# A change to a kernel

A Trainium2 kernel in raw Bass. Each change is traced through the code before it is run; then its result is given, and at the end why.

## The inputs

From the reference program:

~~~python
D_MODEL = 2048
BATCH = 1
SEQ = 2048
DEPTH = 1
CHUNK = 64
MEM_TOKENS = 256
MIX_WIDTH = D_MODEL
A_HEAD_DIM = 64
A_WIDTH = MIX_WIDTH // 2
A_HEADS = A_WIDTH // A_HEAD_DIM
A_KV_HEADS = max(1, A_HEADS // 8)
A_GROUP = A_HEADS // A_KV_HEADS
A_KV_WIDTH = A_KV_HEADS * A_HEAD_DIM
WINDOW = 128
WINDOW_CHUNKS = WINDOW // CHUNK
A_KEYS = WINDOW_CHUNKS * CHUNK
CONV_WIDTH = MIX_WIDTH // 4
CONV_TAPS = 3
MEM_HEADS = 4
MEM_WIDTH = MIX_WIDTH - A_WIDTH - CONV_WIDTH
MEM_HEAD_DIM = MEM_WIDTH // MEM_HEADS
N_BUCKETS = 32
MAX_DISTANCE = WINDOW
EPS = 1e-6
SPLIT_SIZES = (A_WIDTH, A_KV_WIDTH, A_KV_WIDTH, A_WIDTH,
               CONV_WIDTH, CONV_WIDTH, CONV_WIDTH, CONV_WIDTH,
               MEM_WIDTH, MEM_WIDTH)
IN_WIDTH = sum(SPLIT_SIZES)
kernel_name = "hymba_style_swa_sink_shortconv_memxattn_layer"
_drawn_inputs = setup_inputs
def setup_inputs(seed: int = 0) -> dict:
    key = jax.random.key(seed)
    ks = jax.random.split(key, 16)
    f32 = jnp.float32
    x = jax.random.normal(ks[0], (BATCH, SEQ, D_MODEL), f32)
    mem = jax.random.normal(ks[1], (BATCH, MEM_TOKENS, D_MODEL), f32)
    ln_gain = 1.0 + 0.02 * jax.random.normal(ks[2], (DEPTH, D_MODEL), f32)
    w_in = jax.random.normal(ks[3], (DEPTH, D_MODEL, IN_WIDTH), f32) * D_MODEL ** -0.5
    q_norm_a = 1.0 + 0.02 * jax.random.normal(ks[4], (DEPTH, A_HEAD_DIM), f32)
    k_norm_a = 1.0 + 0.02 * jax.random.normal(ks[5], (DEPTH, A_HEAD_DIM), f32)
    sinks = 0.5 * jax.random.normal(ks[6], (DEPTH, A_HEADS), f32)
    conv_w = jax.random.normal(ks[7], (DEPTH, CONV_TAPS, CONV_WIDTH), f32) * CONV_TAPS ** -0.5
    mem_ln_gain = 1.0 + 0.02 * jax.random.normal(ks[8], (DEPTH, D_MODEL), f32)
    w_mem_kv = jax.random.normal(ks[9], (DEPTH, D_MODEL, 2 * MEM_WIDTH), f32) * D_MODEL ** -0.5
    q_norm_m = 1.0 + 0.02 * jax.random.normal(ks[10], (DEPTH, MEM_HEAD_DIM), f32)
    k_norm_m = 1.0 + 0.02 * jax.random.normal(ks[11], (DEPTH, MEM_HEAD_DIM), f32)
    w_out = jax.random.normal(ks[12], (DEPTH, MIX_WIDTH, D_MODEL), f32) * MIX_WIDTH ** -0.5
    rel_bias = 0.5 * jax.random.normal(ks[13], (N_BUCKETS, A_HEADS), f32)
    return {"x": x, "mem": mem, "ln_gain": ln_gain, "w_in": w_in,
            "q_norm_a": q_norm_a, "k_norm_a": k_norm_a, "sinks": sinks, "conv_w": conv_w,
            "mem_ln_gain": mem_ln_gain, "w_mem_kv": w_mem_kv, "q_norm_m": q_norm_m,
            "k_norm_m": k_norm_m, "w_out": w_out, "rel_bias": rel_bias}
def setup_inputs(seed=0):
    import zlib
    import numpy as np
    out = dict(_drawn_inputs(seed))
    spreads = {}
    factors = {'ln_gain': 4.698,
     'q_norm_a': 57.51,
     'k_norm_a': 49.679,
     'sinks': 8.0,
     'mem_ln_gain': 41.3,
     'q_norm_m': 40.006,
     'k_norm_m': 40.375,
     'rel_bias': 8.0}
    for name, (base, spread) in spreads.items():
        noise = np.random.default_rng([zlib.crc32(name.encode()), seed]).standard_normal(out[name].shape)
        drawn = base * np.exp(spread * noise) if base else spread * noise
        out[name] = __import__('jax').numpy.asarray(drawn.astype(out[name].dtype))
    for name, factor in factors.items():
        out[name] = (out[name] * factor).astype(out[name].dtype)
    return out
~~~

## The kernel

This version passes the check below. Parts that the changes do not touch are left out, as marked.

~~~python
import math
from contextlib import ExitStack
import numpy as np
import concourse.bass as bass
from concourse import mybir
F32 = mybir.dt.float32
F32R = mybir.dt.float32r
ALU = mybir.AluOpType
ACT = mybir.ActivationFunctionType
AX = mybir.AxisListType
P = 128
D = 2048
# ... lines 13 to 18 left out
EPS = 1e-6
BUCKETS, MAX_DISTANCE = 32, 128
MASKED = -1e30
TOK = 512
GROUPS = SEQ // TOK
KT = D // P
TT = TOK // P
# ... lines 26 to 49 left out
RSQRT_AT = {FLOW0: (0, 0), FLOW0 + 11: (1, 0), FLOW0 + 12: (1, 1),
# ... lines 51 to 58 left out
MOVE_AT = {s + 6: u for s, u in SCORES_AT.items()}
SPLIT_AT = {s + 2: u for s, u in SCORES_AT.items() if u >= 8}
VALUES_AT = {s + 3: u for s, u in SCORES_AT.items()}
CONV_AT = {FLOW0 + 35 + b: b for b in range(4)}
LAST_SLOT = {}
_s = 0
# ... lines 65 to 73 stand in the diff
PRODUCTS = (("A11", "B11"), ("S2", "T2"), ("A12", "B21"), ("S3", "T3"), ("S1", "T1"), ("A22", "T4"),
            ("S4", "B22"))
T_ROW = {"T1": 0, "T3": 1, "T4": 2, "T2": 3}
OPENS = (0, 1, 4)
HALF_K = KT // 2
PRODUCT_SLOTS = 4
PAIR_SLOTS = len(PRODUCTS) * PRODUCT_SLOTS
PAIRS = 4
# ... lines 82 to 102 left out
def bucket_one_hot():
    rel = np.arange(REL) - (KEYS - 1)
    half, exact = BUCKETS // 2, BUCKETS // 4
# ... lines 106 to 111 left out
def program(nc, x, mem, ln_gain, w_in, q_norm_a, k_norm_a, sinks, conv_w, mem_ln_gain, w_mem_kv,
            q_norm_m, k_norm_m, w_out, rel_bias, one_hot, bias_rows, mixed_rows, w_sums, out):
    x, mem, out = x[0], mem[0], out[0]
    w_in, w_mem_kv, w_out = w_in[0], w_mem_kv[0], w_out[0]
    ctx = ExitStack()
    with ctx:
        def sb(name, shape, dt=F32):
            return ctx.enter_context(nc.sbuf_tensor(name, shape, dt))
        def bank(name, shape):
            return ctx.enter_context(nc.psum_tensor(name, shape, F32))
        def sem(name):
            return ctx.enter_context(nc.semaphore(name))
# ... lines 124 to 140 left out
        stage = sb("stage", [P, TT, 512])
# ... lines 142 to 148 left out
        mem_v = sb("mem_v", [P, 2, 512])
        x_far = nc.alloc_sbuf_tensor_at("x_far", [P, D], F32, offset=vals_at)
        x_bufs = (xt, xt, x_far, xt)
        p1 = xt[:, :].rearrange("p (t c) -> p t c", t=TT)
        u2 = nc.alloc_sbuf_tensor_at("u2", [P, TT, 512], F32, offset=vals_at)
# ... lines 154 to 159 stand in the diff
        probs_t = sb("probs_t", [P, 2, 4, P])
        a_hi = nc.alloc_sbuf_tensor_at("a_hi", [P, 4, 512], F32R, offset=ring_at)
        a_lo = nc.alloc_sbuf_tensor_at("a_lo", [P, 4, 512], F32R, offset=ring_at + 4 * 512 * 4)
        ident = sb("ident", [P, P])
        minus_half = sb("minus_half", [P, 16])
        vec_rows = sb("vec_rows", [VECS, P])
        vecs = sb("vecs", [P, VECS])
        mem_gain, gain = vecs[:, MEM_GAIN:MEM_GAIN + KT], vecs[:, GAIN:GAIN + KT]
        taps = vecs[:, TAPS:TAPS + 12].rearrange("p (t b) -> p t b", t=3)
        norm_in = vecs[:, NORMS:NORMS + 4]
# ... lines 170 to 172 left out
        sink = sb("sink", [P, 8])
        neg_sink = sb("neg_sink", [P, 8])
        prev_mask = sb("prev_mask", [P, 1])
# ... lines 176 to 181 stand in the diff
        q_sq = sb("q_sq", [P, 32])
        q_mean = sb("q_mean", [P, 32])
        q_scale = sb("q_scale", [P, 32])
# ... lines 185 to 191 left out
        rel_tab = sb("rel_tab", [BUCKETS, 16])
        acc = [bank(f"acc{b}", [P, 512]) for b in range(4)]
        ps_s = bank("ps_s", [P, 512])
# ... lines 195 to 200 stand in the diff
        c_dma = sem("c_dma")
        c_pool = sem("c_pool")
        c_dve = sem("c_dve")
# ... lines 204 to 208 left out
        hi_ready = sem("hi_ready")
        lo_ready = sem("lo_ready")
        half_used = sem("half_used")
# ... lines 212 to 221 stand in the diff
        x_flipped = sem("x_flipped")
        x_hi = sem("x_hi")
        x_free = sem("x_free")
# ... lines 225 to 313 left out
        def pair_bank(p):
            return ps_s if p < 2 else ps_z
# ... lines 316 to 318 left out
        def q_blocks(kind):
            return slice(12, 16) if kind == 0 else slice(4 * kind - 4, 4 * kind)
        def next_rows(k):
# ... lines 322 to 327 stand in the diff
                    .rearrange("p (k c) -> p k c", c=P)
            half = (ungated, early)[(tile - 2) // 2]
            at = MEM + P * ((tile - 2) % 2)
            return half[:, :, at:at + P]
        @block.sync
        def _(sp):
            def weights(slot_mod, count, first, src):
                if not first:
                    sp.wait_ge(lo_ready, 2 * (count - 3))
                sp.dma_start(raw[:, slot_mod, :].rearrange("p (j c) -> p j c", c=src.shape[1]),
                             src.rearrange("(j p) c -> p j c", p=P)).then_inc(raw_in[slot_mod], 16)
            def move_probs(g, u):
                sp.wait_ge(turned, g * UNITS + u + 3)
                for i in range(4):
                    sp.dma_start(probs_t[:, u % 2, i, :], blocks_t[32 * i:32 * i + 32, u % 2, :, :]
# ... lines 343 to 349 stand in the diff
                sp.dma_start(vec_rows[NORMS + i:NORMS + i + 1, :].rearrange("o (h d) -> o h d", h=2),
# ... lines 351 to 369 stand in the diff
                    sp.wait_ge(bias_sb, 1)
                    sp.dma_start(bias_rows[:, :, 0:REL],
                                 probs[0:16, 0, 0:REL].unsqueeze(1).broadcast_to([16, CHUNK, REL])
                                 ).then_inc(bias_out, 16)
            sp.wait_ge(bias_out, 16)
            for half in range(2):
# ... lines 376 to 402 left out
            sp.wait_ge(t_stored, 16 * 4 * GROUPS)
            for j in range(OUT_SLOTS):
                r, i, s = j // PAIR_SLOTS, j % PAIR_SLOTS // PRODUCT_SLOTS, j % PRODUCT_SLOTS
                name = PRODUCTS[i][1]
                if name in T_ROW:
                    src = w_sums[r % 2, T_ROW[name], 256 * s:256 * s + 256, :]
                else:
                    row = 1024 * (name[1] == "2") + 256 * s
                    col = 1024 * (r % 2) + 512 * (name[2] == "2")
                    src = w_out[row:row + 256, col:col + 512]
                weights(j % 4, OUT_BASE + j, False, src)
        @block.gpsimd
        def _(pool):
            nc.gpsimd.memset(ident[:, :], 0.0).then_inc(c_pool, 1)
# ... lines 417 to 422 left out
            def low(slot_mod, count):
                for half in range(2):
                    at = 2 * (slot_mod % 2) + half
                    pool.wait_ge(hi_ready, 2 * count + half + 1)
# ... lines 427 to 430 left out
            def rsqrt(dst, src, n, mean, mean_count, done):
                pool.wait_ge(mean, mean_count)
                nc.gpsimd.tensor_tensor(dst, src, minus_half[:, 0:n], ALU.pow).then_inc(done, 1)
            def query_squares(g, kind, part):
                for b in (2 * part, 2 * part + 1):
                    pool.wait_ge(bank_free[b], g * USES + MEM_USES + kind + 2)
                b = 4 * (kind - 1) + 2 * part
# ... lines 438 to 452 stand in the diff
                base = g * GROUP_SLOTS + MEM_SLOTS
                for s in range(GROUP_SLOTS):
                    low((s + 2) % 4, base + s + 2)
                    if s == KV_SLOTS:
                        rsqrt(k_scale[:, :], k_mean[:, :], 8, k_meaned, g + 2, k_rstd)
                    if s in SQUARE_AT:
                        query_squares(g, *SQUARE_AT[s])
                    if s in RSQRT_AT:
                        kind, part = RSQRT_AT[s]
# ... lines 462 to 466 left out
            def add_resid(r, to, t, made, loaded):
                pool.wait_ge(sums_read, READS_A_PAIR * r + made)
                pool.wait_ge(stage_in, 64 * r + loaded)
                nc.gpsimd.tensor_tensor(to[:, t, :], to[:, t, :], stage[:, t, :],
                                        ALU.add).then_inc(resid_added, 1)
            for j in range(OUT_SLOTS):
# ... lines 473 to 481 left out
                if at in (21, 22):
                    for t in (2 * (at - 21), 2 * (at - 21) + 1):
# ... lines 484 to 492 stand in the diff
                act.sem_inc(bank_free[b], MEM_USES)
            def high(slot_mod, count, early_slot=False):
                act.wait_ge(raw_in[slot_mod], (count - slot_mod) * 4 + 16)
                for half in range(2):
                    if not early_slot:
                        act.wait_ge(half_used, 2 * (count - 2) + half + 1)
                    nc.scalar.activation(w_hi[:, 2 * (slot_mod % 2) + half, :],
                                         raw[:, slot_mod, HALF * half:HALF * half + HALF],
                                         ACT.Copy).then_inc(hi_ready, 1)
            def x_load(g, n):
                if n == 2:
                    act.wait_ge(valued, (g + 1) * UNITS + 1)
                else:
# ... lines 506 to 520 stand in the diff
                act.wait_ge(x_meaned, 2 + TT + g * TT + n)
                if tile == 2:
                    act.wait_ge(conv_step, (g + 1) * CONV_STEPS)
                else:
                    act.wait_ge(scored, g * UNITS + {3: 8, 0: 16, 1: 24}[tile])
                nc.scalar.activation(early[:, 4 * tile:4 * tile + 4, :].rearrange("p b t -> p (b t)"),
                                     x_bufs[n][:, :], ACT.Square,
                                     accum_out=x_sq[:, 0:1]).then_inc(x_squares, 1)
            def first_high(k):
                act.wait_ge(x_turned, 8 + k + 1)
                nc.scalar.activation(h_hi[:, k, :], turn_banks[k % 2][:, :], ACT.Copy,
                                     scale=gain[:, k:k + 1]).then_inc(x_hi, 1)
            def mem_high(quad):
                tile, q = quad % 2, quad // 2
                act.wait_ge(x_turned, quad + 1)
                for j in range(4):
                    k = 4 * q + j
                    hi = nc.scalar.activation(mix_hi[:, k, P * tile:P * tile + P],
                                              mem_banks[quad % 4][:, j * P:j * P + P],
                                              ACT.Copy, scale=mem_gain[:, k:k + 1])
                hi.then_inc(x_hi, 1)
            def h_high(g, k):
                act.wait_ge(x_flipped, g * TT + TT + 1)
                act.wait_ge(half_used, 2 * (MEM_SLOTS + (g + 1) * GROUP_SLOTS - SB_SLOTS) + k + 1)
                nc.scalar.activation(h_hi[:, k, :].rearrange("p (t c) -> p t c", c=P),
                                     next_rows(k), ACT.Copy,
                                     scale=gain[:, k:k + 1]).then_inc(x_hi, 1)
# ... lines 548 to 588 left out
            def evacuate(j, name, g, slots):
# ... lines 590 to 592 left out
                elif name in TOKEN_BLOCKS:
                    rows = ungated[:, q_blocks(j - 1), :]
# ... lines 595 to 607 left out
            def gate_tanh(g, m, slots):
                for b in range(4):
# ... lines 610 to 612 left out
                    nc.scalar.activation(stage[:, b, :], acc[b][:, :], ACT.Tanh,
                                         scale=0.5).then_inc(tanh_ready, 1)
            def softmax_exp(g, u):
                U = g * UNITS + u
                if u < 8:
                    act.wait_ge(shifted, U + 1)
                    act.wait_ge(turned, U + 1)
                    for h in range(2):
                        e = nc.scalar.activation(probs[:, u % 2, 256 * h:256 * h + 256],
                                                 ps_s[:, 256 * h:256 * h + 256], ACT.Exp,
                                                 bias=shift[:, h:h + 1],
                                                 accum_out=total[:, h:h + 1])
                else:
                    act.wait_ge(sink_ready, g * 16 + u - 7)
                    nc.scalar.activation(sink_exp[:, :], sink_in[:, :], ACT.Exp)
                    for p in range(4):
                        s = probs[:, u % 2, P * p:P * p + P]
                        e = nc.scalar.activation(s, s, ACT.Exp, bias=shift[:, p:p + 1],
                                                 accum_out=total[:, p:p + 1])
                e.then_inc(exped, 1)
            def probs_high(g, u):
# ... lines 634 to 636 left out
                nc.scalar.activation(pt_hi[:, :], probs_t[:, u % 2, :, :].rearrange("p a q -> p (a q)"),
                                     ACT.Copy).then_inc(pt_high, 1)
            def attention_out(g, u):
# ... lines 640 to 647 left out
                else:
                    a, c = (u - 8) // 8, u % 8
                    o = ps_o[:, :].rearrange("p (h e b q) -> p h b e q", h=2, e=2, b=4)
                    for h in range(2):
                        cp = nc.scalar.activation(
                            ungated[64 * h:64 * h + 64, 4 * a:4 * a + 4, CHUNK * c:CHUNK * c + CHUNK
# ... lines 654 to 690 stand in the diff
                r, i, s = j // PAIR_SLOTS, j % PAIR_SLOTS // PRODUCT_SLOTS, j % PRODUCT_SLOTS
                name = PRODUCTS[i][0]
                if name in ("S3", "S1", "S4"):
# ... lines 694 to 704 left out
                nc.scalar.activation(a_hi[:, 2 * (j % 2) + h, :], a_source(j, h),
                                     ACT.Copy).then_inc(a_hi_ready, 1)
# ... lines 707 to 751 left out
            def rows_of(dram, r, token_half, column_half):
                rows, cols = out_block(r, token_half, column_half)
                return dram[rows, cols].rearrange("(t p) c -> p t c", p=P)
            for j in range(OUT_SLOTS):
# ... lines 756 to 766 left out
                if at == PRODUCT_SLOTS:
                    if r:
                        act.wait_ge(stored["c21"], 16 * r)
                    for t in range(TT):
                        product_stands(act, r, 0, t)
                        nc.scalar.activation(p1[:, t, :], product_banks(r, 0)[t][:, :],
                                             ACT.Copy).then_inc(p1_kept, 1)
# ... lines 774 to 780 left out
                if at == 11:
                    act.wait_ge(resid_added, 12 * r + 4)
                    act.dma_start(stage[:, :, :], rows_of(x, r, 0, 0)).then_inc(stage_in, 16)
                if at == 14:
                    act.wait_ge(sums_read, READS_A_PAIR * r + 8)
                    act.dma_start(rows_of(out, r, 0, 0), stage[:, :, :]).then_inc(stored["c11"], 16)
                if at == 16:
                    act.wait_ge(stored["c11"], 16 * r + 16)
                    act.dma_start(stage[:, :, :], rows_of(x, r, 1, 1)).then_inc(stage_in, 16)
                if at == 20:
                    act.wait_ge(resid_added, 12 * r + 8)
                    act.dma_start(stage[:, :, :], rows_of(x, r, 1, 0)).then_inc(stage_in, 16)
# ... lines 793 to 798 left out
            for t in range(TT):
                act.wait_ge(sums_read, READS_A_PAIR * PAIRS - TT + t + 1)
                rows, cols = out_block(PAIRS - 1, 0, 1)
# ... lines 802 to 805 left out
            act.wait_ge(stored["c12"], 16 * (PAIRS - 1 + TT))
        @block.vector
        def _(dve):
            dve.sem_inc(mixed, 1)
            dve.sem_inc(x_flipped, 1)
            nc.vector.memset(keys[:, :, :], 0.0).then_inc(c_dve, 1)
            nc.vector.memset(v_carry[:, :], 0.0).then_inc(c_dve, 1)
# ... lines 813 to 826 stand in the diff
                dve.wait_ge(x_hi, 8 + k + 1)
                nc.vector.scalar_tensor_tensor(
                    out=h_lo[:, k, :], in0=turn_banks[k % 2][:, :], scalar=gain[:, k:k + 1],
                    in1=h_hi[:, k, :].bitcast(F32), op0=ALU.mult,
                    op1=ALU.subtract).then_inc(x_free, 1)
            def mem_low(quad):
                tile, q = quad % 2, quad // 2
                dve.wait_ge(x_hi, quad + 1)
                for j in range(4):
                    k = 4 * q + j
                    last = nc.vector.scalar_tensor_tensor(
                        out=mix_lo[:, k, P * tile:P * tile + P],
                        in0=mem_banks[quad % 4][:, j * P:j * P + P], scalar=mem_gain[:, k:k + 1],
                        in1=mix_hi[:, k, P * tile:P * tile + P].bitcast(F32),
# ... lines 841 to 847 stand in the diff
                dve.wait_ge(x_rstd, 2 + TT + g * TT + n + 1)
                rows = x_bufs[n][:, :]
# ... lines 850 to 856 stand in the diff
                    "p (k c) -> p k c", c=P)
                for ij in range(first, end):
                    i, j = ij // 4, ij % 4
                    last = nc.vector.transpose(
                        flipped[32 * j:32 * j + 32, :, 32 * i:32 * i + 32],
                        rows[32 * i:32 * i + 32, :, 32 * j:32 * j + 32])
                if end == 16:
                    last.then_inc(x_flipped, 1)
            def h_low(g, k):
                dve.wait_ge(x_hi, 8 + KT + g * KT + k + 1)
                nc.vector.scalar_tensor_tensor(
# ... lines 868 to 870 left out
                    op0=ALU.mult, op1=ALU.subtract).then_inc(x_free, 1)
# ... lines 872 to 881 left out
            def key_means(rows, sq, width, count, raw_wait):
                raw_wait()
                nc.vector.tensor_tensor(sq, rows, rows, ALU.mult).then_inc(k_squared, 1)
                dve.wait_ge(k_squared, count)
                nc.vector.tensor_reduce(k_sq[:, :], sq.rearrange("p (h d) -> p h d", d=width), AX.X,
                                        ALU.add).then_inc(k_summed, 1)
                dve.wait_ge(k_summed, count)
                nc.vector.tensor_scalar(k_mean[:, :], k_sq[:, :], 1.0 / width, EPS,
                                        ALU.mult, ALU.add).then_inc(k_meaned, 1)
            def key_scale(rows, heads, width, count):
                dve.wait_ge(k_rstd, count)
                r = rows.rearrange("p (h d) -> p h d", d=width)
                nc.vector.tensor_tensor(r, r, k_scale[:, :].unsqueeze(2).broadcast_to([P, heads, width]),
                                        ALU.mult).then_inc(k_normed, 1)
# ... lines 896 to 946 left out
            def turn_queries(g, kind, part):
                if part == 0:
                    dve.wait_ge(q_normed, g * 3 + kind + 1)
                rows = ungated[:, q_blocks(kind), :].rearrange("p t (b c) -> p t b c", c=P)
# ... lines 951 to 1059 left out
            def gate(g, m, quarter, units):
                for b in range(4):
                    dve.wait_ge(tanh_ready, g * 16 + m * 4 + b + 1)
                    nc.vector.scalar_tensor_tensor(
                        out=stage[:, b, :], in0=stage[:, b, :], scalar=1.0, in1=acc[b][:, :],
                        op0=ALU.add, op1=ALU.mult).then_inc(bank_free[b], 1)
                if units:
                    dve.wait_ge(o_ready, g * UNITS + units + 1)
                for b in range(4):
                    dve.wait_ge(bank_free[b], g * USES + m + MEM_USES + len(BLOCKS) - 1)
# ... lines 1070 to 1073 left out
            def evacuate(j, name, g, slots):
# ... lines 1075 to 1079 left out
                elif name == "X":
                    for b in range(4):
                        dve.wait_ge(bank_free[b], g * USES + MEM_USES + j)
                        sums_stand(dve, done, b, slots)
                        nc.vector.tensor_tensor(early[:, 8 + b, :], acc[b][:, :],
                                                ungated[:, 8 + b, :], ALU.mult
                                                ).then_inc(bank_free[b], 1)
                elif name == "B":
                    for b in range(4):
# ... lines 1089 to 1113 stand in the diff
            mem_keys = stage[:, 2:4, :].rearrange("p m c -> p (m c)")
            key_means(mem_keys, xt[:, 0:1024], M_HEAD, 1, mem_raw)
            before_scale = FIRST_TURNS[SB_SLOTS + 1][-1] + 1
# ... lines 1117 to 1119 left out
            for k in range(before_scale, FIRST_TURNS[K_TURN_MEM][-1] + 1):
                first_low(k)
            for half in range(2):
                dve.wait_ge(k_turned, half + 1)
                nc.vector.tensor_scalar(mem_k[:, :, P * half:P * half + P],
                                        (ps_o if half == 0 else ps_z)[:, :].rearrange(
                                            "p (h k) -> p h k", h=4),
# ... lines 1127 to 1132 stand in the diff
                name, k = PRODUCTS[i][0], 2 * s + h
                top, low = mixed_of[r // 2 * 2], mixed_of[r // 2 * 2 + 1]
                s2 = low[:, k, :]
                if name == "S3":
                    ins = (low[:, HALF_K + k, :], s2, ALU.subtract)
                elif name == "S1":
                    ins = (top[:, k, :], s2, ALU.add)
# ... lines 1140 to 1151 left out
            def s2_tiles(half, k0):
# ... lines 1153 to 1156 left out
                for k in (k0, k0 + 1):
                    dve.wait_ge(s2_step, 16 * half + 2 * k0 + (k - k0) + 1)
                    nc.vector.tensor_tensor(low[:, k, :], low[:, k, :], low[:, HALF_K + k, :],
                                            ALU.add).then_inc(s2_step, 1)
            def combine(r, i):
# ... lines 1162 to 1175 left out
                for t in range(TT):
                    product_stands(dve, r, i, t)
                    nc.vector.tensor_tensor(out_to[:, t, :], product_banks(r, i)[t][:, :],
                                            addend[:, t, :], ALU.add).then_inc(sums_read, 1)
            for g in range(GROUPS):
                base = g * GROUP_SLOTS + MEM_SLOTS
                last = g == GROUPS - 1
                for s in range(GROUP_SLOTS):
# ... lines 1184 to 1218 left out
                    if s in CONV_AT:
                        if CONV_AT[s] == 0:
                            for b in range(4):
                                dve.wait_ge(bank_free[b], g * USES + MEM_USES + 6)
# ... lines 1223 to 1259 left out
        @block.tensor
        def _(pe):
# ... lines 1262 to 1269 stand in the diff
                nc.tensor.matmul(dst, st[0], mv[1], start=False, stop=False)
                return nc.tensor.matmul(dst, st[1], mv[0], start=False, stop=last)
# ... lines 1272 to 1275 left out
            def feature_slot(s, par, count, uses):
                edge_slot = s == 0 or s == SB_SLOTS - 1
                pe.wait_ge(lo_ready, 2 * count + (2 if edge_slot else 1))
                for h, kk, b in in_order(1, 4, edge_slot):
                    if s == 0 and h == 0:
                        pe.wait_ge(bank_free[b], uses)
# ... lines 1282 to 1291 left out
            def token_slot(s, slots, par, count, uses, hi, lo, tiles):
# ... lines 1293 to 1297 left out
                for h, kk, t in in_order(inner, tiles, edge_slot):
                    if s == 0 and uses is not None and h == kk == 0:
                        pe.wait_ge(bank_free[t], uses)
# ... lines 1301 to 1337 left out
            def before_product(r, i, t):
# ... lines 1339 to 1345 left out
                    pe.wait_ge(o_ready, GROUPS * UNITS + 1)
                else:
# ... lines 1348 to 1354 stand in the diff
                    last = nc.tensor.transpose(mem_banks[quad % 4][:, j * P:j * P + P],
# ... lines 1356 to 1362 stand in the diff
                                               first_rows(2 + t)[:, k, :], ident[:, :])
                last.then_inc(x_turned, 1)
            def scores(g, u):
# ... lines 1366 to 1379 left out
                else:
                    a, c = (u - 8) // 8, u % 8
                    q = a_queries(a)
                    for p in PAIR_ORDER:
                        rows = slice(64 * (p // 2), 64 * (p // 2) + 64)
# ... lines 1385 to 1389 left out
            def values(g, u):
# ... lines 1391 to 1405 left out
                else:
# ... lines 1407 to 1411 left out
                    last = nc.tensor.matmul(ps_o[:, :], v, pt_lo[:, :], start=False, stop=True)
                last.then_inc(valued, 1)
            def turn_keys(g):
                pe.wait_ge(k_normed, g + 2)
                pe.wait_ge(x_free, 8 + KT)
                for t in range(TT):
# ... lines 1418 to 1432 stand in the diff
                for k in FIRST_TURNS[s]:
                    first_turn(k)
                if s == K_TURN_MEM:
                    pe.wait_ge(k_normed, 1)
                    pe.wait_ge(bias_sb, 1)
                    for half in range(2):
# ... lines 1439 to 1443 left out
            for g in range(GROUPS):
                base = g * GROUP_SLOTS + MEM_SLOTS
                at = 0
                for j, name in enumerate(BLOCKS):
                    uses = g * USES + MEM_USES + j
                    for s in range(KV_SLOTS if name == "KV" else SB_SLOTS):
                        if at < KV_SLOTS:
                            pe.wait_ge(x_free, 8 + g * KT + 4 * at + 4)
# ... lines 1452 to 1483 left out
    args.append(nc.dram_tensor("one_hot", a.shape, F32, kind="ExternalInput").ap())
# ... lines 1485 to 1490 left out
~~~

## The check

Each version is built for the chip and then run in the instruction-level simulator with its race detector on. The run must end, and the outputs must be finite and agree with the reference within bounds. A version can fail by a data race, a semaphore race, a deadlock, NaN or inf, wrong values, a read of memory that it has not written, or a refusal by the build. The simulator fills memory that was never written with NaN and refuses most reads of bytes that still belong to an earlier tile.

## Change 1, to the kernel above

~~~diff
--- before.py
+++ after.py
@@ -65,9 +65,14 @@
 for _j, _b in enumerate(BLOCKS):
     _s += KV_SLOTS if _b == "KV" else SB_SLOTS
     LAST_SLOT[_s - 1] = (_j, _b)
-FIRST_TURNS = [[]] * 5 + [[0], [1], [2], [3, 4], [5, 6], [7, 8], [9, 10], [11, 12], [13, 14], [15], []]
+FIRST_TURNS = [[]] * 7 + [[0], [1, 2], [3, 4], [5, 6], [7, 8], [9], [10, 11], [12, 13], [14, 15]]
 K_TURN_MEM = 12
-BIAS_AT = 3
+FIRST_SQUARE_AT = {0: 0, 1: 1, 2: 2, 3: 3, 4: 4, 5: 5}
+FIRST_RSQRT_AT = {s + 1: tile for s, tile in FIRST_SQUARE_AT.items()}
+FIRST_X_LOAD_AT = {4: 0, 5: 1, 6: 2, 7: 3}
+CONSTANTS_AT = 8
+MEM_HIGH_AT = {1: (4, 5), 3: (6, 7)}
+BIAS_AT = 9
 MEM_GAIN, GAIN, TAPS, NORMS, VECS = 0, KT, 2 * KT, 2 * KT + 12, 2 * KT + 16
 REL = KEYS + CHUNK - 1
 ROW = REL + 1
@@ -154,6 +159,7 @@
         u3 = nc.alloc_sbuf_tensor_at("u3", [P, TT, 512], F32, offset=u3_at)
         ring_at = -(-nc.sbuf_base // 32) * 32
         probs = sb("probs", [P, 2, 512])
+        squares = nc.alloc_sbuf_tensor_at("squares", [P, D], F32, offset=ring_at)
         pt_hi = sb("pt_hi", [P, 512], F32R)
         pt_lo = sb("pt_lo", [P, 512], F32R)
         blocks_t = sb("blocks_t", [P, 2, 4, P])
@@ -176,6 +182,7 @@
         x_sq = sb("x_sq", [P, 4])
         x_mean = sb("x_mean", [P, 2])
         x_scale = sb("x_scale", [P, 1])
+        mem_scale = sb("mem_scale", [P, 2])
         k_sq = sb("k_sq", [P, 8])
         k_mean = sb("k_mean", [P, 8])
         k_scale = sb("k_scale", [P, 8])
@@ -195,6 +202,7 @@
         ps_t = bank("ps_t", [P, 512])
         ps_o = bank("ps_o", [P, 512])
         ps_z = bank("ps_z", [P, 512])
+        mem_gain_in = sem("mem_gain_in")
         vecs_in = sem("vecs_in")
         vecs_turned = sem("vecs_turned")
         vecs_ready = sem("vecs_ready")
@@ -212,10 +220,10 @@
         dense_done = sem("dense_done")
         bank_free = [sem(f"bank_free{b}") for b in range(4)]
         x_in = sem("x_in")
-        first_in = [sem(f"first_in{i}") for i in range(2 + TT)]
+        mem_in = [sem(f"mem_in{i}") for i in range(4)]
+        first_in = [sem(f"first_in{i}") for i in range(TT)]
         x_squares = sem("x_squares")
         x_meaned = sem("x_meaned")
-        x_summed = sem("x_summed")
         x_scaled = sem("x_scaled")
         x_rstd = sem("x_rstd")
         x_turned = sem("x_turned")
@@ -322,6 +330,8 @@
             return early[:, :, :].rearrange("p (t a) c -> p t (a c)", t=TT)[:, :, P * k:P * k + P]
         turn_banks = (ps_s, ps_t)
         mem_banks = (ps_s, ps_t, acc[2], acc[3])
+        def rows_in(src, tile):
+            return src[P * tile:P * tile + P, :].rearrange("p (k c) -> p k c", c=P)
         def first_rows(tile):
             if tile < 2:
                 return (xt if tile == 0 else stage[:, :, :].rearrange("p a b -> p (a b)"))[:, :] \
@@ -343,7 +353,10 @@
                                  ).then_inc(moved[u % 2], 16)
             def vec(row, n, src):
                 sp.dma_start(vec_rows[row:row + n, :], src).then_inc(vecs_in, 16)
-            vec(MEM_GAIN, KT, mem_ln_gain[0].rearrange("(k p) -> k p", p=P))
+            sp.dma_start(vec_rows[MEM_GAIN:MEM_GAIN + KT, :],
+                         mem_ln_gain[0].rearrange("(k p) -> k p", p=P)).then_inc(mem_gain_in, 16)
+            for s in range(2):
+                weights(s, s, True, w_mem_kv[256 * s:256 * s + 256, 0:512])
             vec(GAIN, KT, ln_gain[0].rearrange("(k p) -> k p", p=P))
             vec(TAPS, 12, conv_w[0].rearrange("t (b p) -> (t b) p", p=P))
             for i, src in enumerate((q_norm_a, k_norm_a)):
@@ -351,19 +364,20 @@
                              src.unsqueeze(1).broadcast_to([1, 2, A_HEAD])).then_inc(vecs_in, 16)
             vec(NORMS + 2, 1, q_norm_m)
             vec(NORMS + 3, 1, k_norm_m)
-            for s in range(4):
+            for s in range(2, 4):
                 weights(s, s, True, w_mem_kv[256 * s:256 * s + 256, 0:512])
-            for tile in range(TT):
-                sp.dma_start(first_rows(2 + tile), x[P * tile:P * tile + P, :].rearrange(
-                    "p (k c) -> p k c", c=P)).then_inc(first_in[2 + tile], 16)
-            sp.dma_start(probs_t[0:BUCKETS, 0, :, :].rearrange("p a b -> p (a b)")[:, 0:REL],
-                         one_hot).then_inc(c_dma, 16)
-            sp.dma_start(rel_tab[:, :], rel_bias).then_inc(c_dma, 16)
-            for half in range(2):
-                sp.dma_start(sink[64 * half:64 * half + 64, :],
-                             bass.AP(sinks.tensor, half, [[0, 64], [2, 8]]),
-                             allow_slow_non_contiguous=True).then_inc(c_dma, 16)
             for s in range(4, MEM_SLOTS):
+                if s in FIRST_X_LOAD_AT:
+                    tile = FIRST_X_LOAD_AT[s]
+                    sp.dma_start(first_rows(2 + tile), rows_in(x, tile)).then_inc(first_in[tile], 16)
+                if s == CONSTANTS_AT:
+                    sp.dma_start(probs_t[0:BUCKETS, 0, :, :].rearrange("p a b -> p (a b)")[:, 0:REL],
+                                 one_hot).then_inc(c_dma, 16)
+                    sp.dma_start(rel_tab[:, :], rel_bias).then_inc(c_dma, 16)
+                    for half in range(2):
+                        sp.dma_start(sink[64 * half:64 * half + 64, :],
+                                     bass.AP(sinks.tensor, half, [[0, 64], [2, 8]]),
+                                     allow_slow_non_contiguous=True).then_inc(c_dma, 16)
                 weights(s % 4, s, False, w_mem_kv[256 * (s % 8):256 * (s % 8) + 256,
                                                   512 * (s // 8):512 * (s // 8) + 512])
                 if s == BIAS_AT + 5:
@@ -438,15 +452,14 @@
                 q = ungated[:, b:b + 2, :]
                 nc.gpsimd.tensor_tensor(early[:, b:b + 2, :], q, q, ALU.mult).then_inc(q_squared, 1)
             def x_item(tile):
-                rsqrt(x_scale[:, :], x_mean[:, 1:2], 1, x_meaned, tile + 1, x_rstd)
-            x_item(0)
-            x_item(1)
+                rsqrt(mem_scale[:, tile:tile + 1] if tile < 2 else x_scale[:, :], x_mean[:, 1:2], 1,
+                      x_meaned, tile + 1, x_rstd)
             low(0, 0)
             low(1, 1)
             for s in range(MEM_SLOTS):
                 low((s + 2) % 4, s + 2)
-                if s < TT:
-                    x_item(2 + s)
+                if s in FIRST_RSQRT_AT:
+                    x_item(FIRST_RSQRT_AT[s])
                 if s == SB_SLOTS:
                     rsqrt(k_scale[:, :], k_mean[:, :], 8, k_meaned, 1, k_rstd)
             for g in range(GROUPS):
@@ -484,9 +497,11 @@
                         add_resid(r, p1, t, 12, 64)
         @block.scalar
         def _(act):
-            for tile in range(2):
-                act.dma_start(first_rows(tile), mem[P * tile:P * tile + P, :].rearrange(
-                    "p (k c) -> p k c", c=P)).then_inc(first_in[tile], 16)
+            for part in range(2):
+                for tile in range(2):
+                    k = slice(8 * part, 8 * part + 8)
+                    act.dma_start(first_rows(tile)[:, k, :], rows_in(mem, tile)[:, k, :]
+                                  ).then_inc(mem_in[2 * part + tile], 16)
             for s in (exped, probs_t_ready, o_ready):
                 act.sem_inc(s, 1)
             for b in (2, 3):
@@ -506,15 +521,16 @@
                     act.wait_ge(x_flipped, g * TT + min(n, 2) + 1)
                 row = (g + 1) * TOK + X_TILES[n] * P
                 act.dma_start(x_bufs[n][:, :], x[row:row + P, :]).then_inc(x_in, 16)
-            def first_square(tile, rows):
-                if tile:
-                    act.wait_ge(x_summed, tile)
-                for q in range(4):
-                    if tile or q:
-                        act.wait_ge(x_squares, tile * 4 + q)
-                    nc.scalar.activation(ps_z[:, :].rearrange("p (k c) -> p k c", c=P),
-                                         rows[:, 4 * q:4 * q + 4, :], ACT.Square,
-                                         accum_out=x_sq[:, q:q + 1]).then_inc(x_squares, 1)
+            def first_square(tile):
+                if tile < 2:
+                    act.wait_ge(mem_in[tile], 16)
+                    act.wait_ge(mem_in[2 + tile], 16)
+                else:
+                    act.wait_ge(first_in[tile - 2], 16)
+                act.wait_ge(x_meaned, tile)
+                nc.scalar.activation(squares[:, :].rearrange("p (k c) -> p k c", c=P),
+                                     first_rows(tile), ACT.Square,
+                                     accum_out=x_sq[:, 0:1]).then_inc(x_squares, 1)
             def x_square(g, n):
                 tile = X_TILES[n]
                 act.wait_ge(x_in, (g * TT + n) * 16 + 16)
@@ -654,37 +670,41 @@
                                     ].rearrange("p b (e q) -> p b e q", e=2),
                             o[64:128, h], ACT.Copy)
                     cp.then_inc(o_low, 1)
-            act.wait_ge(first_in[0], 16)
-            first_square(0, first_rows(0))
             act.wait_ge(vecs_turned, 1)
-            nc.scalar.activation(vecs[:, :], ps_o[:, 0:VECS], ACT.Copy).then_inc(vecs_ready, 1)
-            act.wait_ge(first_in[1], 16)
-            first_square(1, first_rows(1))
+            nc.scalar.activation(vecs[:, 0:KT], ps_o[:, 0:KT], ACT.Copy).then_inc(vecs_ready, 1)
             act.wait_ge(vecs_ready, 1)
+            mem_high(0)
             high(0, 0, True)
-            for quad in range(8):
-                mem_high(quad)
-                if quad == 1:
-                    high(1, 1, True)
+            mem_high(1)
+            high(1, 1, True)
+            mem_high(2)
+            mem_high(3)
+            act.wait_ge(vecs_turned, 2)
+            nc.scalar.activation(vecs[:, KT:VECS], ps_z[:, KT:VECS],
+                                 ACT.Copy).then_inc(vecs_ready, 1)
             for s in range(MEM_SLOTS):
                 if s == SB_SLOTS - 1:
+                    act.wait_ge(x_rstd, 2)
                     for m in range(2):
                         act.wait_ge(half_used, 2 * SB_SLOTS) if m else act.wait_ge(dense_done, 1)
-                        nc.scalar.activation(stage[:, 2 + m, :], acc[m][:, :],
-                                             ACT.Copy).then_inc(bank_free[m], 1)
+                        nc.scalar.activation(stage[:, 2 + m, :], acc[m][:, :], ACT.Copy,
+                                             scale=mem_scale[:, m:m + 1]).then_inc(bank_free[m], 1)
                 if s == MEM_SLOTS - 1:
                     for m in range(2):
                         act.wait_ge(half_used, 2 * MEM_SLOTS) if m else act.wait_ge(dense_done, 2)
-                        nc.scalar.activation(mem_v[:, m, :], acc[m][:, :],
-                                             ACT.Copy).then_inc(bank_free[m], 1)
+                        nc.scalar.activation(mem_v[:, m, :], acc[m][:, :], ACT.Copy,
+                                             scale=mem_scale[:, m:m + 1]).then_inc(bank_free[m], 1)
                 high((s + 2) % 4, s + 2)
-                if s < TT:
-                    act.wait_ge(first_in[2 + s], 16)
-                    first_square(2 + s, first_rows(2 + s))
+                for quad in MEM_HIGH_AT.get(s, ()):
+                    mem_high(quad)
+                if s in FIRST_SQUARE_AT:
+                    first_square(FIRST_SQUARE_AT[s])
                 if s == BIAS_AT:
                     act.wait_ge(bias_mm, 1)
                     nc.scalar.activation(probs[0:16, 0, 0:REL], ps_o[0:16, 0:REL],
                                          ACT.Copy).then_inc(bias_sb, 1)
+                if s == FIRST_TURNS.index([0]):
+                    act.wait_ge(vecs_ready, 2)
                 for k in FIRST_TURNS[s]:
                     first_high(k)
             def a_high(j, h):
@@ -813,14 +833,15 @@
             nc.vector.memset(carry[:, :, :], 0.0).then_inc(c_dve, 1)
             nc.vector.memset(prev_mask[:, :], MASKED).then_inc(unmasked, 1)
             dve.wait_ge(c_dve, 3)
-            def x_norm(tile, rows):
-                dve.wait_ge(x_squares, tile * 4 + 4)
-                nc.vector.tensor_reduce(x_mean[:, 0:1], x_sq[:, :], AX.X,
-                                        ALU.add).then_inc(x_summed, 1)
-                dve.wait_ge(x_summed, tile + 1)
-                nc.vector.tensor_scalar(x_mean[:, 1:2], x_mean[:, 0:1], 1.0 / D, EPS,
+            def first_mean(tile):
+                if tile:
+                    dve.wait_ge(x_rstd, tile)
+                dve.wait_ge(x_squares, tile + 1)
+                nc.vector.tensor_scalar(x_mean[:, 1:2], x_sq[:, 0:1], 1.0 / D, EPS,
                                         ALU.mult, ALU.add).then_inc(x_meaned, 1)
+            def first_scale(tile):
                 dve.wait_ge(x_rstd, tile + 1)
+                rows = first_rows(tile)
                 nc.vector.tensor_scalar(rows, rows, x_scale[:, 0:1], None,
                                         ALU.mult).then_inc(x_scaled, 1)
             def first_low(k):
@@ -841,7 +862,7 @@
                         op0=ALU.mult, op1=ALU.subtract)
                 last.then_inc(x_free, 1)
             def x_mean_of(g, n):
-                dve.wait_ge(x_squares, (2 + TT) * 4 + g * TT + n + 1)
+                dve.wait_ge(x_squares, 2 + TT + g * TT + n + 1)
                 nc.vector.tensor_scalar(x_mean[:, 1:2], x_sq[:, 0:1], 1.0 / D, EPS,
                                         ALU.mult, ALU.add).then_inc(x_meaned, 1)
             def x_scale_of(g, n):
@@ -850,7 +871,7 @@
                 nc.vector.tensor_scalar(rows, rows, x_scale[:, 0:1], None,
                                         ALU.mult).then_inc(x_scaled, 1)
             def x_flip(g, n, first, end):
-                dve.wait_ge(x_scaled, 2 + TT + g * TT + n + 1)
+                dve.wait_ge(x_scaled, TT + g * TT + n + 1)
                 tile = X_TILES[n]
                 rows = x_bufs[n][:, :].rearrange("p (k c) -> p k c", c=P)
                 flipped = early[:, 4 * tile:4 * tile + 4, :].rearrange("p b t -> p (b t)").rearrange(
@@ -1089,25 +1110,29 @@
                         sums_stand(dve, done, b, slots)
                         y = ungated[:, 8 + b, :]
                         nc.vector.tensor_tensor(y, acc[b][:, :], y, ALU.mult).then_inc(bank_free[b], 1)
-            for tile in range(2):
-                x_norm(tile, first_rows(tile))
-            dve.wait_ge(vecs_ready, 1)
+            for quad in range(4):
+                mem_low(quad)
+            first_mean(0)
+            for quad in (4, 5):
+                mem_low(quad)
+            first_mean(1)
+            first_mean(2)
+            first_scale(2)
+            for quad in (6, 7):
+                mem_low(quad)
+            for tile in range(3, 2 + TT):
+                first_mean(tile)
+                first_scale(tile)
+            dve.wait_ge(vecs_ready, 2)
             for i, width in enumerate((A_HEAD, M_HEAD)):
                 nc.vector.scalar_tensor_tensor(
                     out=key_gain[:, i:i + 1], in0=norm_in[:, 2 * i:2 * i + 1],
                     scalar=width ** -0.5, in1=norm_in[:, 2 * i + 1:2 * i + 2],
                     op0=ALU.mult, op1=ALU.mult).then_inc(c_dve, 1)
-            for quad in range(8):
-                mem_low(quad)
-            for tile in range(2, 2 + TT):
-                x_norm(tile, first_rows(tile))
+            dve.wait_ge(c_dve, 5)
             def mem_raw():
                 for m in range(2):
                     dve.wait_ge(bank_free[m], 1)
-            dve.wait_ge(c_dma, 64)
-            nc.vector.tensor_scalar(neg_sink[:, :], sink[:, :], -1.0, None,
-                                    ALU.mult).then_inc(c_dve, 1)
-            dve.wait_ge(c_dve, 6)
             before_keys = FIRST_TURNS[SB_SLOTS - 1][-1] + 1
             for k in range(before_keys):
                 first_low(k)
@@ -1127,6 +1152,10 @@
                                         key_gain[:, 1:2], None, ALU.mult).then_inc(mem_ready, 1)
             for k in range(FIRST_TURNS[K_TURN_MEM][-1] + 1, KT):
                 first_low(k)
+            dve.wait_ge(c_dma, 64)
+            nc.vector.tensor_scalar(neg_sink[:, :], sink[:, :], -1.0, None,
+                                    ALU.mult).then_inc(c_dve, 1)
+            dve.wait_ge(c_dve, 6)
             dve.wait_ge(bias_in, 16 * 16)
             def a_sum(j, h):
                 r, i, s = j // PAIR_SLOTS, j % PAIR_SLOTS // PRODUCT_SLOTS, j % PRODUCT_SLOTS
@@ -1262,8 +1291,8 @@
             pe.sem_inc(turned, 2)
             pe.sem_inc(valued, 1)
             pe.wait_ge(c_pool, 3)
-            pe.wait_ge(vecs_in, 16 * 7)
-            nc.tensor.transpose(ps_o[:, 0:VECS], vec_rows[:, :], ident[0:VECS, 0:VECS]
+            pe.wait_ge(mem_gain_in, 16)
+            nc.tensor.transpose(ps_o[:, 0:KT], vec_rows[MEM_GAIN:MEM_GAIN + KT, :], ident[0:KT, 0:KT]
                                 ).then_inc(vecs_turned, 1)
             def split_product(dst, st, mv, first, last):
                 nc.tensor.matmul(dst, st[0], mv[0], start=first, stop=False)
@@ -1348,7 +1377,7 @@
                     pe.wait_ge(bank_free[t], GROUPS * USES + MEM_USES)
             def mem_turn(quad):
                 tile, q = quad % 2, quad // 2
-                pe.wait_ge(x_scaled, tile + 1)
+                pe.wait_ge(mem_in[2 * (q // 2) + tile], 16)
                 if quad >= 4:
                     pe.wait_ge(x_free, quad - 3)
                 for j in range(4):
@@ -1356,7 +1385,7 @@
                                                first_rows(tile)[:, 4 * q + j, :], ident[:, :])
                 last.then_inc(x_turned, 1)
             def first_turn(k):
-                pe.wait_ge(x_scaled, 2 + TT)
+                pe.wait_ge(x_scaled, TT)
                 pe.wait_ge(x_free, 8 + k - 1)
                 for t in range(TT):
                     last = nc.tensor.transpose(turn_banks[k % 2][:, t * P:t * P + P],
@@ -1418,15 +1447,20 @@
                     last = nc.tensor.transpose(ps_t[:, P * t:P * t + P],
                                                stage[:, 2, P * t:P * t + P], ident[:, :])
                 last.then_inc(k_turned, 1)
-            for quad in range(8):
+            for quad in range(4):
                 mem_turn(quad)
+            pe.wait_ge(vecs_in, 16 * 6)
+            nc.tensor.transpose(ps_z[:, 0:VECS], vec_rows[:, :], ident[0:VECS, 0:VECS]
+                                ).then_inc(vecs_turned, 1)
             for s in range(MEM_SLOTS):
                 if s < SB_SLOTS and s % 2 == 0:
                     pe.wait_ge(x_free, s + 2)
                 token_slot(s % 8, SB_SLOTS, s % 2, s, 1 if s == 8 else None, mix_hi, mix_lo, 2)
+                for quad in MEM_HIGH_AT.get(s, ()):
+                    mem_turn(quad)
                 if s == BIAS_AT:
                     pe.wait_ge(c_dma, 64)
-                    pe.wait_ge(vecs_ready, 1)
+                    pe.wait_ge(vecs_ready, 2)
                     nc.tensor.matmul(ps_o[0:16, 0:REL], rel_tab[:, :],
                                      probs_t[0:BUCKETS, 0, :, :].rearrange("p a b -> p (a b)")[:, 0:REL],
                                      start=True, stop=True).then_inc(bias_mm, 1)
~~~

### Trace

**Step 1, the hunks.**
- Tables: `FIRST_TURNS` shifts to slots 7..15. `FIRST_SQUARE_AT`, `FIRST_RSQRT_AT`, `FIRST_X_LOAD_AT`, `CONSTANTS_AT`, `MEM_HIGH_AT` are new, and `BIAS_AT` becomes 9.
- Memory: `squares` at `ring_at`, and `mem_scale` [P,2].
- Semaphores: `mem_gain_in` and `mem_in[4]` are added, `first_in` shrinks to 4, `x_summed` goes.
- SP: gain rows come first, then weights 0 and 1, then the vectors. The x tiles and constants move into the slot loop.
- Pool: rsqrt of mem tiles goes into `mem_scale`; `x_item` runs at slots 1..6.
- ACT: mem loads in halves, one square per tile, `vecs` copied in two parts, `mem_high` split, evacuations scaled.
- DVE: `first_mean`/`first_scale`, new counts, `neg_sink` later.
- PE: two vector transposes (`ps_o`, `ps_z`), and mem turns 4..7 inside the loop.

**Step 2, the algebra.** Mem rows are no longer scaled before the product. Does the scale return? Tokens are the partitions of `acc[m]`, so `scale=mem_scale[:, m:m + 1]` multiplies each token's row, for keys in `stage[:, 2 + m, :]` and for values in `mem_v`. The row factor commutes with the projection, and the key norm follows the evacuation. The value is unchanged up to rounding. A per-partition scale on a Copy also appears in `first_high`.

**Step 3, vectors.** `vecs_in` gets GAIN, TAPS, two norms, NORMS+2 and NORMS+3: six DMAs, 96 = `16 * 6`. The gain rows are on `mem_gain_in`, waited by PE before the first transpose, so the second may read all of `vec_rows`. Transpose one has in [16,128], identity [16,16], out [128,16]. ACT copies columns 0..15 from `ps_o`, then 16..47 from `ps_z` after `vecs_turned` 2. DVE reads mem gain only after `x_hi`, which follows ACT's `vecs_ready` 1; norms come after `vecs_ready` 2; `first_high` after the same wait at slot 7. `ps_o` is rewritten at slot 9 by PE after `vecs_ready` 2, and that wait also covers the later `ps_z` turn.

**Step 4, does `squares` collide?** It spans 8192 bytes: `probs` 2·512·4 = 4096, `pt_hi` 2048, `pt_lo` 2048, exactly filled. `blocks_t` begins beyond it. Successive squares: tile t waits `x_meaned` t, which DVE raises after `x_squares` t, so both the buffer and `x_sq[:, 0:1]` are free. Next user: `probs[0:16, 0, 0:REL]` at ACT slot 9. ACT passed `x_turned` 9 at slot 7, whose transpose waited `x_scaled` 4, hence x_rstd 6, x_meaned 6 and x_squares 6. Ordered by completions.

**Step 5, mem turns and banks.** Quads 0..3 have q = 0,1 and read blocks 0..7, so `mem_in[2*(q//2)+tile]` is part 0. Quads 4..7 read blocks 8..15, part 1. Quad 4 reuses `ps_s` after `x_free` 1 and quad 7 reuses `acc[3]` after `x_free` 4. Slot 0 wants `x_free` 2, slot 2 wants 4, slot 4 wants 6, slot 6 wants 8: each covers the two tiles of the four blocks used. `first_turn(0)` needs `x_free` 7, so the quad 4 read of `ps_s` is past. `first_turn(1)` needs 8. ACT and DVE do not read one quad's bank together, since `mem_low` waits `x_hi` for the same quad, raised by the last of four in-order activations.

**Step 6, could the start deadlock?** ACT does mem_high 0, high 0, mem_high 1, high 1, mem_high 2 and 3, then waits `vecs_turned` 2; PE raises it after its four turns and depends only on DMAs. DVE lowers 0..3, so PE slot 0 runs.
- Slot 0: ACT high(2) needs half_used 2, then square 0; DVE mean 0.
- Slot 1: ACT high(3) needs half_used 4 (PE slot 1); PE turns 4,5; ACT mem_high 4,5; square 1 needs x_meaned 1, already raised. Pool low(3), then rsqrt 0.
- DVE mem_low 4,5, mean 1 needs x_rstd 1 and x_squares 2. Mean 2 needs x_rstd 2 (pool slot 2, after low(4), after PE slot 2, which needs x_free 4). ACT square 2 needs x_meaned 2.
- `first_scale(2)` needs x_rstd 3: pool slot 3 after low(5), ACT high(5), PE slot 3. None of these needs quads 6,7. Then mem_low 6,7 gives x_free 8, wanted first by slot 6.
- Tile 5: ACT slot 5 square needs `first_in[3]`; SP issues it at s=7 after weights 6, which wait lo_ready 6, from pool slot 0. x_rstd 6 comes at pool slot 6 after low(8): half_used 14, PE slot 6. Weights 8 need lo_ready 10, pool slot 2. It closes.

**Step 7, the middle and end.** PE slot 7 then `first_turn(0)` waits x_scaled 4, reached. ACT slot 7 waits x_rstd 2, evacuates, high(9), first_high(0). DVE: before_keys = 1, so first_low(0), then key_means on bank_free 1. before_scale = 5 needs turns through slot 9. The bias product needs c_dma 64, four DMAs issued at SP s=8. Pool rsqrt of keys at slot 8 follows low(10), which needs PE slot 8. Key scaling stands partly in lines left out. At slot 12 PE does first_turn(9) with x_free 16, meaning first_low(7); DVE runs lows 5..9 after the key scale. PE then needs k_normed 1 and bias_sb 1, both earlier. Slot 15: first_turn(15) needs x_free 22, low(13); DVE's tail loop is range(10, 16). SP's `s == BIAS_AT + 5` is 14, inside range(4,16), and bias_sb comes from ACT slot 9.

**Step 8, the scalar buffers.** Can pool overwrite `x_scale` while `first_scale` reads it? Pool's next write waits x_meaned from `first_mean(tile+1)`, issued behind `first_scale(tile)` on DVE. The Trainium skill ("VectorE: DVE Perf Modes") says an op behind another does not start until the pipeline empties, unless it is not held, and that the drain is no data-visibility fence. That warning concerns a dependent read; here the earlier op's input must be consumed before the later op, itself behind a strict FIFO, completes. So the read is over. `x_mean[:, 1:2]` is rewritten only after x_rstd of the previous tile. `mem_scale` columns are written once each, and `x_rstd` 2 covers both.

**Step 9, reused rows.** `stage[:, 2 + m, :]` at slot 7 overwrites mem tile 1. PE's last turn (7) came after slot 3, before half_used 16 or dense_done 1; square 1 finished before x_meaned 2. `xt` squares on DVE follow bank_free 1, hence the same PE work. In-place `first_scale` follows x_squares of that tile. x tiles load into `ungated`/`early`, with no visible earlier writer.

**Step 10, counts later.** x_squares starts groups at 6: `2 + TT + g * TT + n + 1` agrees. x_scaled now totals 4 before the groups: `x_flip` uses `TT + ...` and `first_turn` uses `TT`. x_meaned, x_rstd, x_turned, x_hi and x_free keep totals 6, 6, 24, 24, 24. `c_dve` is 3, 5, then 6 after `neg_sink`, all waited. Uses of these counts in omitted lines cannot be checked. Growth is `mem_scale` alone; no total can be formed.

**Step 11, weighing.** No printed line leads to a fault. The riskiest new access is `squares` over `probs`/`pt_hi`/`pt_lo`, closed by `pe.wait_ge(x_scaled, TT)` together with ACT's `x_turned` wait. What remains is the `x_scale` overwrite, resting on DVE completion order, and the unseen lines. The forecast is that the version passes.

Verdict before the run: it passes the check (chance of passing: 86 in 100).

### Result

The version passed the check. It also gave the right result on a Trainium2 chip.

## Why change 1 passed

A near version failed with a data race:

~~~text
PsumBankConflict: PSUM bank conflict (core 0): PE WRITE(ps_o) and the earlier Activation READ(ps_o) both use PSUM bank 6, partitions 0-31, and nothing orders them: the earlier instruction is Activation instruction #5 and engine PE is only synchronized with Activation instructions through #0.
Prior Instruction I-3657 : ACT Activation wait:S[vecs_turned]>=1 out=[dt.float32@vecs_set:[[48, 128], [1, 16]]] in=[dt.float32@ps_o_set:[[512, 128], [1, 16]], 0, 1, 0] func=ActivationFunctionType.Copy  update:S[vecs_ready]++1
[cut]
~~~

From that version to this one:

~~~diff
--- before.py
+++ after.py
@@ -681,5 +681,5 @@
             mem_high(3)
             act.wait_ge(vecs_turned, 2)
-            nc.scalar.activation(vecs[:, KT:VECS], ps_o[:, 64 + KT:64 + VECS],
+            nc.scalar.activation(vecs[:, KT:VECS], ps_z[:, KT:VECS],
                                  ACT.Copy).then_inc(vecs_ready, 1)
             for s in range(MEM_SLOTS):
@@ -835,4 +835,6 @@
             dve.wait_ge(c_dve, 3)
             def first_mean(tile):
+                if tile:
+                    dve.wait_ge(x_rstd, tile)
                 dve.wait_ge(x_squares, tile + 1)
                 nc.vector.tensor_scalar(x_mean[:, 1:2], x_sq[:, 0:1], 1.0 / D, EPS,
@@ -1449,5 +1451,5 @@
                 mem_turn(quad)
             pe.wait_ge(vecs_in, 16 * 6)
-            nc.tensor.transpose(ps_o[:, 64:64 + VECS], vec_rows[:, :], ident[0:VECS, 0:VECS]
+            nc.tensor.transpose(ps_z[:, 0:VECS], vec_rows[:, :], ident[0:VECS, 0:VECS]
                                 ).then_inc(vecs_turned, 1)
             for s in range(MEM_SLOTS):
~~~

The change turns the vector rows twice. PE first writes `ps_o[:, 0:KT]`, and ACT copies it out under `vecs_turned` 1. PE then runs four mem turns, waits only for `vecs_in`, and writes the full transpose. No PE wait up to that point covers ACT's first copy.

The second transpose is safe because it goes to another bank: `nc.tensor.transpose(ps_z[:, 0:VECS], ...)`. Nothing printed touches `ps_z` before it, since the squares that used it now write `squares` in SBUF. ACT reads `ps_z[:, KT:VECS]` after `vecs_turned` 2, and PE reuses `ps_o` at slot 9 only after `pe.wait_ge(vecs_ready, 2)`.

The near version wrote `ps_o[:, 64:64 + VECS]` instead. Its message names the PE write and ACT's `[1, 16]` read guarded by `vecs_turned>=1`, both in bank 6, with PE synchronized only through Activation #0. Disjoint columns do not help: the PSUM page says that two engines on one bank and quadrant collide whatever the address.

The other differing line, `dve.wait_ge(x_rstd, tile)`, keeps DVE from rewriting `x_mean[:, 1:2]` before Pool has read it. The message does not test it, and no run of a version lacking it alone is shown.

The trace in hindsight. Step 3 touches the deciding place: it puts the two transposes in `ps_o` and `ps_z`. It never asks whether PE's second write is ordered after ACT's first read, so the bank choice was not recognised as the protection, and step 11 ranks `squares` as riskiest instead. Step 8 does find what the `x_rstd` wait protects.

False, step 6: "depends only on DMAs". PE also waits `pe.wait_ge(c_pool, 3)` before its first transpose; Pool raises that, so no cycle follows.

The pass settles the doubt over `x_scale` for the checker. Parts of steps 7 and 10 rested on left-out lines, as they said, and the pass shows no fault there.

To carry over. When one PSUM transpose is split into two with another engine reading between them, check that the second write either waits for the first read or goes to a different bank or quadrant; other columns of the same bank and quadrant are not enough.
